# A change to a kernel

A Trainium2 kernel in raw Bass. Each change is traced through the code before it is run; then its result is given, and at the end why.

## The inputs

From the reference program:

~~~python
D_MODEL = 1024
BATCH = 1
SEQ = 256
DEPTH = 2
GRID_W = 64
MEM_LEN = 256
HEAD_DIM = 64
Q_BLOCK = 128
ROPE_THETA = 10000.0
LN_EPS = 1e-5
RMS_EPS = 1e-6
NA_HEADS = 4
NA_ROWS = 8
NA_COLS = 16
GQA_HEADS = 8
GQA_KV_HEADS = 2
GQA_GROUP = GQA_HEADS // GQA_KV_HEADS
MLA_HEADS = 4
MLA_Q_RANK = 256
MLA_KV_RANK = 128
MLA_NOPE = 64
MLA_ROPE = 32
MLA_V = 64
N_BRANCH = 3
A_WIDTH = NA_HEADS * HEAD_DIM
B_WIDTH = GQA_HEADS * HEAD_DIM
C_WIDTH = MLA_HEADS * MLA_V
IN_SPLITS = (A_WIDTH, A_WIDTH, A_WIDTH,
             B_WIDTH, GQA_KV_HEADS * HEAD_DIM, GQA_KV_HEADS * HEAD_DIM,
             MLA_Q_RANK, MLA_KV_RANK, MLA_ROPE,
             N_BRANCH * D_MODEL)
IN_COLS = sum(IN_SPLITS)
MEM_HEADS = 4
MEM_HEAD_DIM = D_MODEL // MEM_HEADS
D_FF = ((8 * D_MODEL // 3 + 127) // 128) * 128
N_EXPERTS = 8
TOP_K = 2
N_DENSE = (DEPTH + 1) // 2
N_MOE = DEPTH // 2
ALPHA = (2 * DEPTH) ** 0.25
BETA = (8 * DEPTH) ** -0.25
ATT_HEADS = D_MODEL // HEAD_DIM
MAX_REACH = 2048
def setup_inputs(seed=0):
    out = dict(first_inputs(seed))
    for name, value in second_inputs(seed + 1).items():
        if name != "x":
            out[name + "_2"] = value
    return out
def setup_inputs(seed=0):
    import zlib
    import numpy as np
    out = dict(_drawn_inputs(seed))
    spreads = {}
    factors = {'na_rpb': 2.83,
     'gqa_q_norm': 8.0,
     'gqa_k_norm': 8.0,
     'mla_q_norm': 4.377,
     'mla_kv_norm': 3.814,
     'ssm_a_re_2': 200.0,
     'ssm_glu_b_2': 8.0,
     'ssm_a_im_2': 30.76,
     'ssm_log_dt_2': 34.648,
     'ssm_b_re_2': 42.792,
     'ssm_b_im_2': 42.856,
     'ssm_c_re_2': 43.44,
     'ssm_c_im_2': 42.568}
    for name, (base, spread) in spreads.items():
        noise = np.random.default_rng([zlib.crc32(name.encode()), seed]).standard_normal(out[name].shape)
        drawn = base * np.exp(spread * noise) if base else spread * noise
        out[name] = jnp.asarray(drawn.astype(out[name].dtype))
    for name, factor in factors.items():
        out[name] = (out[name] * factor).astype(out[name].dtype)
    return out
~~~

## The kernel

This version passes the check below. Parts that the changes do not touch are left out, as marked.

~~~python
import itertools
from contextlib import ExitStack, contextmanager
import numpy as np
import concourse.bass as bass
from concourse import mybir
ALU = mybir.AluOpType
ACT = mybir.ActivationFunctionType
F32 = mybir.dt.float32
U32 = mybir.dt.uint32
AX = mybir.AxisListType
P = 128
T = 256
NT = T // P
D = 1024
KD = D // P
DEPTH = 2
GRID_W = 64
# ... lines 18 to 21 left out
NA_HEADS, NA_COLS = 4, 16
# ... lines 23 to 26 left out
D_FF = ((8 * D // 3 + 127) // 128) * 128
KF = D_FF // P
N_EXPERTS = 8
# ... lines 30 to 33 left out
Z_WIDTHS = [512, 512, 416, 512] + [512] * 6
# ... lines 35 to 43 left out
EVEN_IN, EVEN_OUT = 5120, 1536
# ... lines 45 to 52 left out
SLOT = 4096
NSLOT, ALL_SLOTS = 6, 5
HID_CHUNKS = D_FF // 256
DOWN_GROUPS = [3, 3, 3, 3, 2, 2, 2, 2, 2]
QUAD = 32
N_GROUPS, GROUP, PASSES = 2, 4, 3
LIGHT, FEW = 2 * QUAD, 3 * QUAD
SLOTS, PUT_BLOCKS = 2 * P + 2 * QUAD, 4
PASS_SLOT = (0, 2 * P, P)
PASS_HID = (0, 512, 256)
HID_ROW = 640
# ... lines 64 to 70 stand in the diff
SUM_CHUNKS = (1, 3, 5, 7)
SUM_STEP = 2
UNREAD_CHUNKS = [(0, 9)] + [(1, c) for c in range(2, HID_CHUNKS, 2)]
DOWN_TURNS = (((0, 1, 2),), ((0, 1), (2,)))
C_ID, C_COSB, C_SINB, C_COSC, C_SINC, C_COS2, C_SIN2, C_MASK = 0, 128, 192, 256, 288, 320, 336, 352
C_TIME, C_IOTA8 = 736, 992
# ... lines 77 to 80 left out
def few_slot(first, i):
    return (first + FEW_FIRST + i) % NSLOT
# ... lines 83 to 96 left out
        self.eng, self.sems = eng, sems
# ... lines 98 to 102 left out
    def at(self, name, count):
        return self.sems(name), self.value(name, count)
    def next(self, name, k=1):
        self.seen[name] = self.seen.get(name, 0) + k
        return self.at(name, self.seen[name])
# ... lines 108 to 111 left out
        before = dict(self.seen)
# ... lines 113 to 123 left out
    def __init__(self, name, n, views, filled="banks_filled", uses=0):
        self.name, self.n, self.views, self.filled = name, n, views, filled
        self.next, self.uses = 0, [uses] * n
        self.order = list(range(n))
    def emptied(self, b):
        return f"{self.name}{b}_emptied"
def program(nc, d, out, stop=None):
    ctx = ExitStack()
    with ctx:
        def sb(name, shape, dt=F32):
            return ctx.enter_context(nc.sbuf_tensor(name, shape, dt))
        sem_table = {}
        def sems(name):
# ... lines 137 to 151 stand in the diff
        stats = sb("stats", [P, NT, 2, 6])
        first_columns = sb("first_columns", [P, 2, KD])
# ... lines 154 to 156 left out
        smax = sb("smax", [P, 2, NT])
# ... lines 158 to 164 left out
        gate = sb("gate", [P, NT, N_EXPERTS + 1])
        tmp8 = sb("tmp8", [P, NT, N_EXPERTS])
        chosen = sb("chosen", [P, NT, N_EXPERTS])
        place = sb("place", [P, NT, N_EXPERTS + 1])
        most = sb("most", [P, 1])
        count_key = sb("count_key", [P, N_EXPERTS])
        ranked = sb("ranked", [P, N_EXPERTS])
        order_i = sb("order_i", [P, N_EXPERTS], U32)
        over_second = sb("over_second", [P, NT, N_EXPERTS])
        order_f = sb("order_f", [P, N_EXPERTS])
# ... lines 175 to 182 stand in the diff
        e_min = sb("e_min", [P, 2, 2, NT])
        e_sum = sb("e_sum", [P, 2, 2, NT])
# ... lines 185 to 230 left out
        few_hid = few_hid_flat.rearrange("p (b n) -> p b n", b=2)
        h_rows = att[:, 0:2048].rearrange("p (t n) -> p t n", t=NT)
        few_T = [[att[:, 2048 + k * SLOTS:2048 + (k + 1) * SLOTS] for k in range(KD)],
# ... lines 234 to 243 left out
        few_silu = head_gain[:, :].rearrange("p (b n) -> p b n", n=256)
# ... lines 245 to 299 left out
        pairs = Banks("pair", 2, pair_mem)
# ... lines 301 to 303 left out
        jobs, tiles_used = {}, [0]
        ended_in = {}
        block = ctx.enter_context(nc.Block())
# ... lines 307 to 312 stand in the diff
            return STAGES.index(stage) < n_stages
        PER_EXPERT = {"all_filled": HID_CHUNKS * 2 + 2, "all_pair0_emptied": 7, "all_pair1_emptied": 6,
                      "all_bank0_emptied": 3, "all_bank1_emptied": 3, "all_bank2_emptied": 3, "all_bank3_emptied": 2,
                      "silu_done": HID_CHUNKS}
        for s in range(ALL_SLOTS):
            PER_EXPERT[f"all{s}_landed"] = 16 * 4
            PER_EXPERT[f"all{s}_used"] = 4
        IN_FEW = {"banks_filled": 1 + N_GROUPS * (1 + HID_CHUNKS * PASSES + 3 + 4) + KD,
                  "pair0_emptied": 7, "pair1_emptied": 6, "bank0_emptied": 21, "bank1_emptied": 21,
                  "bank2_emptied": 21, "bank3_emptied": 21}
        IN_FEW_STEPS = {"picks_ready": NT * (N_GROUPS - 1), "gated_ready": N_GROUPS - 1, "few_silu_done": N_GROUPS * HID_CHUNKS * PASSES,
                        "last_half_ready": 1, "hidden_turned": N_GROUPS * HID_CHUNKS}
        @block.tensor
        def _(pe):
            L = Line(pe, sems)
# ... lines 328 to 333 stand in the diff
                ins = pe.matmul(o, lhsT, rhs, **flags)
                if slot_owed[0] is not None:
                    ins.then_inc(sems(slot_owed[0]), 1)
                    slot_owed[0] = None
                return ins
# ... lines 339 to 356 left out
            def end_late(ins, name):
                ring, b, _, use = jobs[name]
                filled["banks_filled"] += 1
                jobs[name] = (ring, b, filled["banks_filled"], use)
                end(ins)
            def end(ins, ring=banks):
                ins.then_inc(sems(ring.filled), 1)
            def emptied(name):
                ring, b, _, use = jobs[name]
                return L.at(ring.emptied(b), use)
# ... lines 367 to 390 left out
            def few_fill(loads=1):
                n = few_tiles[0]
                few_tiles[0] += 1
                s = few_slot(tiles_used[0], n)
                few_taken[s] += loads
                pe.wait_ge(*L.at(f"few{s}_landed", 16 * few_taken[s]))
                return s
            def few_pair(shared=False):
                if shared:
                    s = few_fill(2)
                    return [(s, 0), (s, SLOT // 2)]
                return [(few_fill(), 0), (few_fill(), 0)]
# ... lines 403 to 408 left out
            def product(name, lhsT, k_tiles, widths, group):
                tiles = weight_tiles(k_tiles, widths, group)
# ... lines 411 to 429 left out
            def entry(name, tname, src, widths, ready, in_halves=False):
                ahead, tiles, rows = {}, {}, set()
# ... lines 432 to 513 left out
            def heads(name, specs, filler=iter(()), steps=2, before=lambda i: None, behind=lambda i: None):
                n = len(specs)
                for i in range(n + 2):
                    filling[0] = (name, min(i, n - 1))
                    before(i)
                    if i < n:
                        qk, v, width, natural = specs[i]
# ... lines 521 to 537 left out
                    if i >= 2:
                        m = i - 2
                        qk, v, width, natural = specs[m]
# ... lines 541 to 829 left out
            def dense_ffn(name, tname):
                assert tiles_used[0] == first_ffn_tile
                outs, tiles = [], []
# ... lines 833 to 895 left out
            def first_accumulators(name):
                first = begin(pairs, (name, "A"), late=True)
# ... lines 898 to 908 left out
            def seven_rows(name, rows, sums, tokens_of, ready, each_row, last_sum=None):
                early, later = begin(pairs, (name, "A"), late=True), begin(pairs, (name, "B"), late=True)
# ... lines 911 to 1044 left out
            def few_up_pass(g, c, q, o, pair):
                for k in range(KD):
                    if c == 0 and q == 0:
                        pe.wait_ge(*emptied(("few_T", g, k)))
                    for j in range(4):
                        s, at = pair[owner(q, j)]
                        tile = weights[:, s, at + 512 * k:at + 512 * k + 512]
                        out, flow = o[QUAD * j:QUAD * j + QUAD, :], tile
                        if q == 1:
                            out = out[:, 0:256].rearrange("p (a n) -> p a n", a=2)
                            flow = tile.rearrange("p (a h n) -> p a h n", a=2, h=2)[:, :, j // 2, :]
                        ins = mm(out, few_T[g][k][:, quad_columns(q, j)], flow, start=(k == 0), stop=(k == KD - 1))
                        yield k == KD - 1, j, ins
# ... lines 1058 to 1073 left out
            def few_pass(q, steps, pair, name=None):
                (a, _), (b, _) = pair
                for last, j, ins in steps:
                    if last and a != b and (q, j) in ((1, 2), (2, 1)):
                        ins.then_inc(sems(f"few{a}_used"), 1)
                if name:
                    end_late(ins, name)
                if q and name:
# ... lines 1082 to 1095 stand in the diff
                        few_gather(1, c - 1)
                    if q == 1 and (g, c) == (0, PUT_CHUNK):
# ... lines 1098 to 1108 left out
            def few_down(g, passes):
# ... lines 1110 to 1114 left out
                for n, nk in enumerate(few_steps(g, passes)):
                    final = k0 + nk == KF
                    pe.wait_ge(*L.at("hidden_turned", HID_CHUNKS * g + (k0 + nk + 1) // 2))
                    for q in passes:
                        if q != 1:
                            pair = few_pair(shared=nk * D < SLOT)
# ... lines 1121 to 1179 left out
            def moe():
# ... lines 1181 to 1189 left out
                mm(o[:, 0:8], upper, chosen[:, 0, :], start=True, stop=True)
                mm(o[:, 8:16], ones, chosen[:, 0, :], start=True, stop=False)
# ... lines 1192 to 1201 stand in the diff
                after, L.seen = L.seen, seen
                with pe.Else():
                    for s in range(ALL_SLOTS):
                        pe.sem_inc(sems(f"all{s}_used"), 1)
                    for ring, used in zip((pairs, banks), uses):
                        for i in range(ring.n):
                            pe.wait_ge(*L.at(ring.emptied(i), used[i]))
# ... lines 1209 to 1212 left out
                    for s in range(NSLOT):
                        pe.sem_inc(sems(f"few{s}_used"), few_uses(tiles_used[0], s))
                    pe.sem_inc(sems("banks_filled"), IN_FEW["banks_filled"])
# ... lines 1216 to 1218 left out
            def ffn(l):
                if l == 0:
                    dense_ffn(("ffn", 0), ("hT", "ffn", l))
                else:
                    pe.wait_ge(*L.next("router_landed", 16))
                    o = begin(pairs, ("router", l), late=True)
                    for t in range(NT):
# ... lines 1226 to 1228 left out
                        for k in range(KD):
                            if k % 4 == 0:
                                pe.wait_ge(*emptied((("hT", "ffn", l), t, k // 4)))
# ... lines 1232 to 1235 left out
            def even():
# ... lines 1237 to 1387 left out
                tiles = []
# ... lines 1389 to 1408 left out
            def odd():
# ... lines 1410 to 1431 left out
                for c in range(2):
                    both, third = begin(pairs, ("do", c), late=True), begin(banks, ("do", c, "third"), late=True)
                    first, second, last = both[:, 0, :], both[:, 1, :], begin(banks, ("do", c, "last"), late=True)
# ... lines 1435 to 1490 left out
        def consumer(L):
            def filled(name):
                return L.at(jobs[name][0].filled, jobs[name][2])
            def bank(name):
                ring, b, _, _ = jobs[name]
                return ring.views[b], sems(ring.emptied(b))
            def emptied(name):
                ring, b, _, use = jobs[name]
                return L.at(ring.emptied(b), use)
            return filled, bank, emptied
# ... lines 1501 to 1503 left out
        def _(ve):
            L = Line(ve, sems)
            filled, bank, emptied = consumer(L)
            norms = [0]
            def link(ins):
                ins.then_inc(sems("vector_step"), 1)
                ve.wait_ge(*L.next("vector_step"))
# ... lines 1511 to 1532 left out
            def norm_slot():
                s = norms[0] % 2
                norms[0] += 1
                ve.wait_ge(*L.next(f"norm_par{s}_landed", 16))
                return norm_par[:, s, 0, :], norm_par[:, s, 1, :]
# ... lines 1538 to 1559 left out
                      .then_inc(sems("normed"), 1)
                else:
                    ve.scalar_tensor_tensor(h[:, t, :], h[:, t, :], rstd[:, t, 0:1], b, ALU.mult, ALU.add)\
                      .then_inc(sems("normed"), 1)
# ... lines 1564 to 1574 left out
                      .then_inc(sems("normed"), 1)
# ... lines 1576 to 1591 left out
                                        ALU.mult, ALU.mult).then_inc(sems("normed"), 1)
# ... lines 1593 to 1614 left out
            def mixer(l):
# ... lines 1616 to 1826 left out
                rows = hT[:, :, :].rearrange("p (r x) t -> p r x t", x=2)
# ... lines 1828 to 1852 left out
            def cross(l):
                memory = big_flat[:, 0:2048].rearrange("p (t n) -> p t n", t=NT)
                base = (first_ffn_tile + HID_CHUNKS + len(FEW_DOWN) if l else 0) + first_mem_tile
# ... lines 1856 to 1900 left out
                weight_sums(base + 6, xo_sums, 3)
                for m in range(1, MEM_HEADS):
                    store((name, "value", m), m)
# ... lines 1904 to 1909 stand in the diff
                ve.wait_ge(*emptied(("router", 1)))
                for t in range(NT):
                    ins = ve.max(top[:, t, :], logit[:, t, :])
                link(ins)
                for t in range(NT):
                    ins = ve.tensor_scalar(over_second[:, t, :], logit[:, t, :], top[:, t, 1:2], None, ALU.is_ge)
# ... lines 1916 to 1931 left out
                link(ve.memset(gate[:, :, 8:9], 0.0))
                ve.wait_ge(*filled(("counts",)))
                o, free = bank(("counts",))
# ... lines 1935 to 1941 stand in the diff
                ve.wait_ge(*filled(("places",)))
# ... lines 1943 to 1949 stand in the diff
                ranked_columns(place, rank_place)
                ve.wait_ge(*L.next("count_ready"))
# ... lines 1952 to 1969 left out
            def picks(g):
                for t in range(NT):
                    at = rank_place[:, t, :].rearrange("p (x g y) -> p g x y", x=2, g=2)[:, g, :, :]
                    first, third = pick[:, t, 0:2 * P], pick[:, t, 2 * P:SLOTS]
# ... lines 1974 to 1977 left out
                    ve.tensor_tensor(third.rearrange("p (y n) -> p y n", y=2),
                                     bc(const[:, C_TIME + 1 + LIGHT:C_TIME + 1 + FEW], 1, [P, 2, QUAD]),
                                     bc(at[:, 0, :], 2, [P, 2, QUAD]), ALU.is_equal).then_inc(sems("picks_ready"), 1)
                ve.wait_ge(*L.next("picks_ready", NT))
            def gated_picks(g):
                for t in range(NT):
# ... lines 1984 to 1988 left out
                    for copy_of in range(2):
                        own = 2 * P + (P + LIGHT) * copy_of
                        other = 2 * P + LIGHT + LIGHT * copy_of
                        o = gated[g][:, t, own:own + LIGHT].rearrange("p (y n) -> p y n", y=2)
                        ve.memset(gated[g][:, t, other:other + LIGHT], 0.0)
# ... lines 1994 to 2009 stand in the diff
                        ins = ve.transpose(dst, src)
                return ins
            def few_gathered(g, k):
                copy(("few_T", g, k), few_T[g][k], lambda o: o[:, 0:SLOTS])
# ... lines 2014 to 2016 left out
            def few_group(g):
                if g == 0:
                    few_put(0)
                    ve.wait_ge(*emptied(("few_put", 0)))
                    picks(1)
# ... lines 2022 to 2035 stand in the diff
                        if q == 1 and g == 0 and 1 <= c <= KD:
# ... lines 2037 to 2045 left out
                else:
# ... lines 2047 to 2052 left out
                    ve.tensor_copy(few_y[2][:, 512:D], o[:, 1, :]).then_inc(free, 1)
# ... lines 2054 to 2234 left out
            def rows_added_in_turn(name, par, alpha, halves=False):
                k5, k1 = d_kept
                early, early_free = bank((name, "A"))
# ... lines 2238 to 2268 left out
            def rows_added(name, par, alpha=1.0):
# ... lines 2270 to 2278 left out
                first, second = bank((name, "A"))[0], bank((name, "B"))[0]
# ... lines 2280 to 2306 left out
            def ffn(l):
                if l == 0:
                    ve.wait_ge(*filled((("hT", "ffn", l), 1, 1)))
# ... lines 2310 to 2317 stand in the diff
                            ve.wait_ge(*L.next("norm_par1_landed", 16))
                        pre_row(t, norm_par[:, 1, 0, :])
                    moe(row)
                    row(1)
                    norms[0] += 1
# ... lines 2323 to 2622 left out
        def _(act):
# ... lines 2624 to 2672 left out
            def rows(name, roots=1):
# ... lines 2674 to 2682 left out
            def crossed_chunk(name, c):
# ... lines 2684 to 2687 left out
                def gate(t, ready):
# ... lines 2689 to 2727 left out
            def mixer(l):
# ... lines 2729 to 2747 left out
                def keep(x, label):
                    gate = ("g", l, x)
# ... lines 2750 to 2851 left out
            for l in range(DEPTH):
# ... lines 2853 to 2871 left out
                if on(f"ffn{l}"):
# ... lines 2873 to 2877 left out
                    else:
# ... lines 2879 to 2881 left out
                        largest = act.value_load(most_i[0:1, 0:1], min_val=0, max_val=2 * KEY * T)
                        with act.If(largest > KEY * FEW):
                            with L.loop(N_EXPERTS, PER_EXPERT):
                                ffn_body(("ffn", l))
                        with act.Else():
                            for g in range(N_GROUPS):
                                for c in range(HID_CHUNKS):
# ... lines 2889 to 2896 stand in the diff
                act.wait_ge(*L.next("biases_set"))
                time = const[:, C_TIME:C_TIME + T]
                def turns(b):
# ... lines 2900 to 2904 left out
                    act.activation(S, C, ACT.Identity, bias=bias_values[:, 0:1]).then_inc(sems("turns_ready"), 1)
# ... lines 2906 to 2924 left out
                for t in range(NT):
                    row_root(t)
                    act.wait_ge(*L.at("normed", NT * 6 + 1 + 2 * t))
# ... lines 2928 to 2957 left out
                for f in range(4):
                    ins = act.activation(e_sig[:, f, :], o[:, f // 2, f % 2 * T:(f % 2 + 1) * T], ACT.Sigmoid,
                                         bias=ssm_cols[:, 1, f:f + 1])
# ... lines 2961 to 2984 left out
            if on("odd"):
                def opened(c):
                    g = odd_T[:, 4 * c:4 * c + 4, :]
                    act.activation(g, g, ACT.Silu).then_inc(sems("pool_gates_open"), 1)
                tiles = [("dz", 2), ("dz", 3)] + [("dgT", c) for c in range(4)]
                for i, name in enumerate(tiles):
                    if i:
                        act.wait_ge(*emptied(tiles[i - 1]))
# ... lines 2993 to 2995 left out
                act.wait_ge(*emptied(tiles[-1]))
# ... lines 2997 to 3010 left out
                act.activation(rstd[:, 1, 0:1], rstd[:, 1, 2:3], ACT.Sqrt, scale=1.0 / D, bias=rstd[:, 1, 1:2])\
                   .then_inc(sems("root_ready"), 1)
        @block.gpsimd
# ... lines 3014 to 3026 stand in the diff
                    gp.wait_ge(*L.at("rows_embedded", 1))
                    gp.wait_ge(*L.at("normed", NT * (n - 1) + (n == 8)))
                gp.dma_start(norm_par[:, n % 2, :, :].rearrange("p a n -> p (a n)"),
                             d["norms"][n:n + 1, :].to_broadcast([P, 2 * D])).then_inc(sems(f"norm_par{n % 2}_landed"), 16)
            gp.wait_ge(*L.next("const_landed", 16))
            gp.dma_start(router_w[:, :, :], d["router"].rearrange("p (k n) -> p k n", n=N_EXPERTS))\
              .then_inc(sems("router_landed"), 16)
            gp.dma_start(ssm_par[:, :, :], d["ssm_par"].rearrange("p (c j) -> p c j", c=3))\
              .then_inc(sems("ssm_par_landed"), 16)
            for l in range(DEPTH):
                if on(f"mix{l}"):
                    if l:
                        gp.wait_ge(*L.at("normed", NT * 2))
# ... lines 3040 to 3047 stand in the diff
                        for hh in range(2):
                            gp.dma_start(bias[:, hh, :, :], d["bias"][l, 2 * m + hh].rearrange("p (t k) -> p t k", t=NT))\
                              .then_inc(sems(f"bias{hh}_landed"), 16)
                if on(f"mem{l}"):
# ... lines 3052 to 3068 stand in the diff
                    gp.wait_ge(*L.next("pool_step"))
                def rotate(t):
                    for name in ("eq", "ek"):
                        for c in range(2):
                            gp.wait_ge(*emptied((name, c, t)))
# ... lines 3074 to 3083 left out
                    gp.tensor_tensor(x2, x2, t2, ALU.add).then_inc(sems("e_rotated"), 1)
                    gp.wait_ge(*L.next("e_rotated"))
                for b in range(SSM_TILES // 2):
                    S, C = sinT[:, b % 2, :, :], cosT[:, b % 2, :, :]
                    gp.wait_ge(*L.next("scans_ready"))
                    if b >= 2:
                        gp.wait_ge(*L.next("states_used"))
                    gp.tensor_tensor(ta, C, scanned[:, 1, :, :], ALU.mult)
                    gp.tensor_tensor(tb, S, scanned[:, 0, :, :], ALU.mult).then_inc(sems("pool_step"), 1)
                    gp.wait_ge(*L.next("pool_step"))
                    gp.tensor_tensor(ssm_state[b % 2][:, 1, :, :], ta, tb, ALU.add).then_inc(sems("im_ready"), 1)
                    gp.wait_ge(*L.next("im_ready"))
                    if b in (5, 6):
                        rotate(b - 5)
            if on("odd"):
# ... lines 3099 to 3108 stand in the diff
                i = n[0]
                n[0] += 1
                s = i % NSLOT
                if s in lent:
                    sp.wait_ge(*L.at(f"few{s}_used", lent.pop(s)))
                into(s, i // NSLOT, src, width)
            def load_all(i, src, width):
                s = i % ALL_SLOTS
                sp.wait_ge(*L.at(f"all{s}_used", i // ALL_SLOTS + 1))
                sp.dma_start(weights[:, s, 0:width], src).then_inc(sems(f"all{s}_landed"), 16)
            def into(s, before, src, width):
                if before:
                    sp.wait_ge(*L.at(f"slot{s}_used", before))
                sp.dma_start(weights[:, s, 0:width], src).then_inc(sems(f"slot{s}_landed"), 16)
# ... lines 3123 to 3132 left out
            def few_loads(first):
                taken = [0] * NSLOT
                fill = 0
                for g in range(N_GROUPS):
                    mine = [2 * g, 2 * g + 1, 4 + 2 * g, 5 + 2 * g]
                    parts = [("moe_up", 4096 * c, 4096, pair) for c in range(HID_CHUNKS) for pair in range(2)]
                    for passes in DOWN_TURNS[g]:
                        steps = few_steps(g, passes)
# ... lines 3141 to 3150 stand in the diff
                                if taken[s]:
                                    sp.wait_ge(*L.at(f"few{s}_used", taken[s]))
                                else:
                                    sp.wait_ge(*L.at(f"slot{s}_used", sum(j % NSLOT == s for j in range(first))))
                            sp.dma_start(weights[:, s, into:into + width], src).then_inc(sems(f"few{s}_landed"), 16)
                            if width == SLOT or into:
# ... lines 3157 to 3159 left out
            def token_row(t):
                sp.dma_start(h[:, t, :], d["x"][t * P:(t + 1) * P, :]).then_inc(sems(f"x{t}_landed"), 16)
            half = KD // 2 * Z_WIDTHS[0]
            token_row(0)
            sp.dma_start(const[:, C_ID:C_ID + P], d["const"][:, C_ID:C_ID + P]).then_inc(sems("ident_landed"), 16)
            sp.dma_start(weights[:, 0, 0:half], d["w_in"][0][:, 0:half]).then_inc(sems("half_tile_landed"), 16)
# ... lines 3166 to 3168 left out
            sp.dma_start(weights[:, 0, half:2 * half], d["w_in"][0][:, half:2 * half]).then_inc(sems("slot0_landed"), 16)
            n[0] += 1
            for l in range(DEPTH):
                if on(f"mix{l}"):
                    parts = weight_tiles(KD, Z_WIDTHS, KD)
                    for c, _, nk, w, off in parts[:4]:
                        if (l, c) != (0, 0):
                            load(d["w_in"][l][:, off:off + nk * w], nk * w)
                        if (l, c) == (0, 1):
                            sp.dma_start(const[:, P:C_END], d["const"][:, P:C_END]).then_inc(sems("const_landed"), 16)
# ... lines 3179 to 3192 left out
                if on(f"ffn{l}"):
                    if l == 0:
                        for src, width in expert(d["ffn_up"][0], d["ffn_down"][0], FEW_DOWN):
# ... lines 3196 to 3201 stand in the diff
                        sp.wait_ge(*L.next("count_ready"))
                        largest = sp.value_load(most_i[0:1, 0:1], min_val=0, max_val=2 * KEY * T)
# ... lines 3204 to 3209 stand in the diff
                                for i, (src, width) in enumerate(expert(up, down, DOWN_GROUPS)):
                                    load_all(i, src, width)
                        with sp.Else():
                            for _ in loads:
                                pass
                        lent.update((s, few_uses(first, s)) for s in range(NSLOT))
# ... lines 3216 to 3230 left out
            rows = out.rearrange("a (t p) n -> p (a t) n", p=P)
            parts = ((0, 0, D), (1, 0, D // 2), (1, D // 2, D))
            for t, a, z in parts:
                sp.wait_ge(*L.next("rows_done"))
                sp.dma_start(rows[:, t, a:z], h[:, t, a:z]).then_inc(sems("out_stored"), 16)
            sp.wait_ge(sems("out_stored"), 16 * len(parts))
# ... lines 3237 to 3239 left out
    out, at = np.empty((P, k // P * n), w.dtype), 0
    starts = [sum(widths[:c]) for c in range(len(widths))]
    for c, k0, nk, width, off in weight_tiles(k // P, widths, group):
# ... lines 3243 to 3249 left out
def _window_index():
    rows = T // GRID_W
    r, c = np.arange(T) // GRID_W, np.arange(T) % GRID_W
    first = np.clip(c - NA_COLS // 2, 0, GRID_W - NA_COLS)
# ... lines 3254 to 3269 left out
    for at, rot in ((C_COSB, HD), (C_COSC, ROPE_C)):
# ... lines 3271 to 3296 left out
def _layout(i):
# ... lines 3298 to 3301 left out
    norms = [(a["emb_ln_g"], a["emb_ln_b"])]
# ... lines 3303 to 3369 left out
~~~

## The check

Each version is built for the chip and then run in the instruction-level simulator with its race detector on. The run must end, and the outputs must be finite and agree with the reference within bounds. A version can fail by a data race, a semaphore race, a deadlock, NaN or inf, wrong values, a read of memory that it has not written, or a refusal by the build. The simulator fills memory that was never written with NaN and refuses most reads of bytes that still belong to an earlier tile.

## Change 1, to the kernel above

~~~diff
--- before.py
+++ after.py
@@ -64,7 +64,9 @@
 KEY = 8
 FEW_DOWN = [4, 4, 4, 4, 4, 2]
 LAST_DOWN = [4, 4, 4, 4, 2, 2, 2]
-FEW_FILLS = N_GROUPS * (GROUP * (HID_CHUNKS + len(FEW_DOWN) - 1) + 2)
+EARLY = 2
+EARLY_AT = 2048
+FEW_FILLS = N_GROUPS * (GROUP * (HID_CHUNKS + len(FEW_DOWN) - 1) + 2) - EARLY
 FEW_FIRST = -FEW_FILLS % NSLOT
 FEW_AHEAD = GROUP
 PUT_CHUNK = HID_CHUNKS - 1
@@ -137,15 +139,20 @@
             if name not in sem_table:
                 sem_table[name] = ctx.enter_context(nc.semaphore(name))
             return sem_table[name]
-        weights = sb("weights", [P, NSLOT, SLOT])
+        big_at = NSLOT * SLOT
+        after_big = big_at + NT * EVEN_IN
+        bias_at = after_big + 2048 + 1024 + 1024
+        tiles = sb("tiles", [P, bias_at + 2048 + SLOT])
+        weights = tiles[:, 0:big_at].rearrange("p (s n) -> p s n", n=SLOT)
+        big_flat = tiles[:, big_at:after_big]
+        hT = tiles[:, after_big:after_big + 2048].rearrange("p (k t) -> p k t", t=T)
+        prob, probT, bias = [tiles[:, at:at + 1024].rearrange("p (b t n) -> p b t n", b=2, t=NT)
+                             for at in (after_big + 2048, after_big + 3072, bias_at)]
+        gate_tokens = tiles[:, bias_at + 1024:bias_at + 2048]
+        norm_par = tiles[:, bias_at + 2048:bias_at + 2048 + SLOT].rearrange("p (s a n) -> p s a n", s=2, a=2)
+        early_at = [bias_at, big_at + EARLY_AT]
         h = sb("h", [P, NT, D])
-        hT = sb("hT", [P, KD, T])
-        big_flat = sb("big", [P, NT * EVEN_IN])
         att = sb("att", [P, 6144])
-        prob = sb("prob", [P, 2, NT, T])
-        probT = sb("probT", [P, 2, NT, T])
-        bias = sb("bias", [P, 2, NT, T])
-        norm_par = sb("norm_par", [P, 2, 2, D])
         head_gain = sb("head_gain", [P, 1024])
         const = sb("const", [P, C_END])
         k_rope = sb("k_rope", [P, NT, ROPE_C])
@@ -175,8 +182,9 @@
         rank_place = sb("rank_place", [P, NT, N_EXPERTS])
         rank_gate = sb("rank_gate", [P, NT, N_EXPERTS])
         bias_values = sb("bias_values", [P, 3])
-        gate_tokens = sb("gate_tokens", [P, 1024])
-        most_i = sb("most_i", [P, 1], mybir.dt.int32)
+        moe_i = sb("moe_i", [P, 4], mybir.dt.int32)
+        most_i, where_i, other_i = moe_i[:, 0:1], moe_i[:, 1:3], moe_i[:, 3:4]
+        class_key, first_bonus = gate[:, 0, 0:N_EXPERTS], gate[:, 1, 0:N_EXPERTS]
         ssm_par = sb("ssm_par", [P, 3, SSM_TILES])
         ssm_s = sb("ssm_s", [P, 16, SSM_TILES])
         ssm_cols = sb("ssm_cols", [P, 2, 4])
@@ -307,6 +315,7 @@
         first_mem_tile = len(Z_WIDTHS) + 2 + 3 + 2
         first_ffn_tile = first_mem_tile + 4 + 4
         first_odd_tile = first_ffn_tile + HID_CHUNKS + len(FEW_DOWN) + len(Z_WIDTHS) + 2 + 3 + 2 + 4 + 4 + 8 + 1 + 2 + 2 + 2
+        first_moe_tile = first_ffn_tile + HID_CHUNKS + len(FEW_DOWN) + len(Z_WIDTHS) + 2 + 3 + 2 + 8
         STAGES = ["emb", "mix0", "mem0", "ffn0", "mix1", "mem1", "ffn1", "even", "odd"]
         n_stages = len(STAGES) if stop is None else STAGES.index(stop) + 1
         def on(stage):
@@ -328,6 +337,7 @@
             filled = {"banks_filled": 0, "all_filled": 0}
             few_tiles, few_taken = [0], [0] * NSLOT
             all_tiles = [0]
+            first_at = []
             slot_owed = [None]
             filling = [None]
             def mm(o, lhsT, rhs, **flags):
@@ -1082,14 +1092,41 @@
                     slot_owed[0] = f"few{b}_used"
                 elif q:
                     ins.then_inc(sems(f"few{b}_used"), 1)
+            def first_expert_rows(c, k, where):
+                base = few_slot(tiles_used[0], 3 * c + 1) * SLOT + 512 * k
+                return tiles[:, base:base + early_at[0] - few_slot(tiles_used[0], 1) * SLOT + 512][:, bass.ds(where, 512)]
+            def few_early_pass(c, q, o, s, other):
+                w = QUAD if q == 1 else 2 * QUAD
+                for k in range(KD):
+                    if c == 0 and q == 0:
+                        pe.wait_ge(*emptied(("few_T", 0, k)))
+                    for x in range(2):
+                        tile = weights[:, s, 512 * k:512 * k + 512] if x else first_expert_rows(c, k, first_at[q // 2])
+                        at = PASS_SLOT[q] + w * x
+                        ins = mm(o[w * x:w * x + w, :], few_T[0][k][:, at:at + w], tile, start=(k == 0), stop=(k == KD - 1))
+                        if (q, k, x) == (2, KD - 1, 0):
+                            ins.then_inc(sems(f"few{other}_used"), 1)
+                end_late(ins, ("few_up", 0, c, q))
+                if q:
+                    slot_owed[0] = f"few{s}_used"
             def few_up(g, c):
-                pair = few_pair()
+                early = g == 0 and c < EARLY
+                if early:
+                    pe.wait_ge(*L.at(f"early{c}_landed", 16))
+                    mine, other = few_fill(), few_fill()
+                else:
+                    pair = few_pair()
                 for q in range(PASSES):
-                    if q == 2:
+                    if q == 2 and early:
+                        mine = few_fill()
+                    elif q == 2:
                         pair = few_pair()
                     name = ("few_up", g, c, q)
                     o = begin(banks, name, late=True)
-                    few_pass(q, few_up_pass(g, c, q, o, pair), pair, name)
+                    if early:
+                        few_early_pass(c, q, o, mine, other)
+                    else:
+                        few_pass(q, few_up_pass(g, c, q, o, pair), pair, name)
                     if q == 0 and (g, c) == (0, 0):
                         few_put(0)
                     if q == 1 and g == 0 and 1 <= c <= KD:
@@ -1192,10 +1229,15 @@
                 end(mm(o[:, 8:16], upper, chosen[:, 1, :], start=False, stop=True))
                 unread_products(6)
                 largest = few_gather_all(0)
+                assert early_at[0] - early_at[1] == SLOT * (few_slot(tiles_used[0], 1) - few_slot(tiles_used[0], 4))
                 start = counts()
                 seen, uses = dict(L.seen), [list(ring.uses) for ring in (pairs, banks)]
                 pairs.next = banks.next = 0
                 with pe.If(largest <= KEY * FEW):
+                    pe.wait_ge(*L.next("where_ready"))
+                    for i in range(2):
+                        first_at.append(pe.value_load(where_i[0:1, i:i + 1], min_val=0, max_val=early_at[0]
+                                                      - few_slot(tiles_used[0], 1) * SLOT))
                     few_group(0)
                     few_group(1)
                     few_last_sums_ended()
@@ -1904,6 +1946,9 @@
                 rows_added_in_turn(("xo", l), norm_slot(), ALPHA, True)
             def route():
                 ve.memset(ones, 1.0)
+                link(ve.tensor_scalar(first_bonus, const[:, C_IOTA8:C_IOTA8 + 8], 0.0, 0.5, ALU.is_equal, ALU.mult))
+                ve.scalar_tensor_tensor(first_bonus, const[:, C_IOTA8:C_IOTA8 + 8], -1.0 / 16, first_bonus,
+                                        ALU.mult, ALU.add)
                 ve.wait_ge(*filled(("router", 1)))
                 o, free = bank(("router", 1))
                 ve.tensor_copy(logit[:, :, :], o[:, 0, 0:NT * 8].rearrange("p (t n) -> p t n", t=NT)).then_inc(free, 1)
@@ -1935,7 +1980,12 @@
                 ve.scalar_tensor_tensor(count_key[:, :], o[:, 0:8], float(KEY), iota8, ALU.mult, ALU.subtract).then_inc(free, 1)
                 ve.wait_ge(*emptied(("counts",)))
                 link(ve.max(ranked[:, :], count_key[:, :]))
-                ve.max_index(order_i[:, :], ranked[:, :], count_key[:, :]).then_inc(sems("order_ready"), 1)
+                link(ve.scalar_tensor_tensor(class_key, count_key[:, :], ranked[:, 3:4], first_bonus,
+                                             ALU.is_ge, ALU.add))
+                link(ve.max(order_f[:, :], class_key))
+                ve.max_index(order_i[:, :], order_f[:, :], class_key).then_inc(sems("order_ready"), 1)
+                ve.wait_ge(*L.next("order_ready"))
+                ve.tensor_tensor(other_i[:, :], order_i[:, 0:1], order_i[:, 4:5], ALU.add).then_inc(sems("other_ready"), 1)
                 link(ve.tensor_scalar(most[:, :], ranked[:, 4:5], float(KEY * (FEW - LIGHT)), ranked[:, 0:1], ALU.add, ALU.max))
                 ve.tensor_copy(most_i[:, :], most[:, :]).then_inc(sems("count_ready"), 1)
                 ve.wait_ge(*L.next("chosen_ready"))
@@ -1943,7 +1993,6 @@
                 o, free = bank(("places",))
                 ve.tensor_tensor(place[:, :, 0:8], o[:, 0:16].rearrange("p (t n) -> p t n", t=NT), chosen[:, :, :],
                                  ALU.mult).then_inc(free, 1)
-                ve.wait_ge(*L.next("order_ready"))
                 link(ve.tensor_copy(order_f[:, :], order_i[:, :]))
                 link(ve.tensor_tensor(by_rank[:, :, :], bc(order_f[:, :], 2, [P, 8, 8]), bc(iota8, 1, [P, 8, 8]), ALU.is_equal))
                 ve.wait_ge(*emptied(("places",)))
@@ -1994,16 +2043,17 @@
                         ins = ve.tensor_tensor(o, third, bc(at[:, 0, :], 2, [P, 2, QUAD]), ALU.mult)
                 ins.then_inc(sems("gated_ready"), 1)
                 L.passed("gated_ready")
-            def few_turned(c, q):
-                for j in range(4):
+            def few_turned(c, q, early=False):
+                for j in range(2 if early else 4):
                     rows = slice(QUAD * j, QUAD * j + QUAD)
                     for r in range(4):
-                        if q == 1:
+                        if q == 1 and not early:
                             cols = slice(PASS_HID[q] + QUAD * r, PASS_HID[q] + QUAD * r + QUAD)
                             at = (2 * c + j // 2) * SLOTS + PASS_SLOT[q] + QUAD * (j % 2)
                             src, dst = few_hid[rows, c % 2, cols], few_hidT[QUAD * r:QUAD * r + QUAD, at:at + QUAD]
                         else:
-                            src = few_hid[rows, c % 2, PASS_HID[q]:PASS_HID[q] + 2 * P]\
+                            at = PASS_HID[2 if early else q]
+                            src = few_hid[rows, c % 2, at:at + 2 * P]\
                                 .rearrange("p (a r n) -> p a r n", a=2, r=4)[:, :, r, :]
                             dst = few_hidT[QUAD * r:QUAD * r + QUAD, 2 * c * SLOTS:2 * (c + 1) * SLOTS]\
                                 .rearrange("p (a n) -> p a n", a=2)[:, :, PASS_SLOT[q] + QUAD * j:PASS_SLOT[q] + QUAD * j + QUAD]
@@ -2022,14 +2072,15 @@
                     gated_picks(1)
                 for c in range(HID_CHUNKS):
                     for q in range(PASSES):
-                        w = P if q == 1 else 2 * P
+                        early = q == 1 and g == 0 and c < EARLY
+                        w, rows, at = (2 * P, 2 * QUAD, PASS_HID[2]) if early else (P if q == 1 else 2 * P, P, PASS_HID[q])
                         ve.wait_ge(*L.next("few_silu_done"))
                         ve.wait_ge(*filled(("few_up", g, c, q)))
                         o, free = bank(("few_up", g, c, q))
-                        ve.tensor_tensor(few_hid[:, c % 2, PASS_HID[q]:PASS_HID[q] + w],
-                                         few_silu[:, (PASSES * c + q) % 4, 0:w], o[:, w:2 * w], ALU.mult).then_inc(free, 1)
+                        ve.tensor_tensor(few_hid[0:rows, c % 2, at:at + w], few_silu[0:rows, (PASSES * c + q) % 4, 0:w],
+                                         o[0:rows, w:2 * w], ALU.mult).then_inc(free, 1)
                         ve.wait_ge(*emptied(("few_up", g, c, q)))
-                        ins = few_turned(c, q)
+                        ins = few_turned(c, q, early)
                         if q == PASSES - 1:
                             ins.then_inc(sems("hidden_turned"), 1)
                             L.passed("hidden_turned")
@@ -2310,8 +2361,11 @@
                     link(ve.tensor_scalar(h[:, :, :], h[:, :, :], ALPHA, None, ALU.mult))
                     dense_ffn(("ffn", 0))
                 else:
-                    after = norm_slot()
+                    after = [norm_par[:, norms[0] % 2, i, :] for i in range(2)]
+                    norms[0] += 1
                     def row(t, between=lambda: None):
+                        if t == 0:
+                            ve.wait_ge(*L.next("norm_par0_landed", 16))
                         row_norm(t, *after)
                         between()
                         if t == 0:
@@ -2889,8 +2943,9 @@
                                     for q in range(PASSES):
                                         act.wait_ge(*filled(("few_up", g, c, q)))
                                         o, _ = bank(("few_up", g, c, q))
-                                        w = P if q == 1 else 2 * P
-                                        act.activation(few_silu[:, (PASSES * c + q) % 4, 0:w], o[:, 0:w], ACT.Silu)\
+                                        early = q == 1 and g == 0 and c < EARLY
+                                        w, used = (2 * P, 2 * QUAD) if early else (P if q == 1 else 2 * P, P)
+                                        act.activation(few_silu[0:used, (PASSES * c + q) % 4, 0:w], o[0:used, 0:w], ACT.Silu)\
                                            .then_inc(sems("few_silu_done"), 1)
             if on("even"):
                 tau = ssm_s[:, 4, :]
@@ -3014,13 +3069,20 @@
         def _(gp):
             L = Line(gp, sems)
             filled, bank, emptied = consumer(L)
-            norms = [0]
             gp.memset(bias_values[:, 0:1], ROUND)
             gp.memset(bias_values[:, 2:3], RMS_EPS)
             gp.memset(bias_values[:, 1:2], TURN / 4).then_inc(sems("biases_set"), 1)
-            def norm_params():
-                n = norms[0]
-                norms[0] += 1
+            def first_expert_at():
+                span = float(early_at[0] - few_slot(first_moe_tile, 1) * SLOT)
+                gp.wait_ge(*L.next("order_ready"))
+                gp.tensor_copy(smax[:, 0, 0:1], order_i[:, 0:1]).then_inc(sems("pool_step"), 1)
+                gp.wait_ge(*L.next("pool_step"))
+                gp.tensor_scalar(smax[:, 1, 0:1], smax[:, 0, 0:1], 0.0, span, ALU.is_equal, ALU.mult)
+                gp.tensor_scalar(smax[:, 1, 1:2], smax[:, 0, 0:1], 0.0, span, ALU.is_gt, ALU.mult)\
+                  .then_inc(sems("pool_step"), 1)
+                gp.wait_ge(*L.next("pool_step"))
+                gp.tensor_copy(where_i[:, :], smax[:, 1, :]).then_inc(sems("where_ready"), 1)
+            def norm_params(n):
                 if n >= 10:
                     gp.wait_ge(*L.at("row_summed", NT))
                 elif n >= 2:
@@ -3040,8 +3102,8 @@
                     gp.dma_start(head_gain[:, :], d["head_gain"][l:l + 1, :].to_broadcast([P, 1024]))\
                       .then_inc(sems("head_gain_landed"), 16)
                     if l == 0:
-                        norm_params()
-                        norm_params()
+                        norm_params(0)
+                        norm_params(1)
                     for m in range(PAIRS_A):
                         if m or l:
                             gp.wait_ge(*emptied((("m", l - (m == 0)), "score", (m - 1) % PAIRS_A)))
@@ -3052,17 +3114,22 @@
                     gp.wait_ge(*L.at("merged", 4 * (l + 1)))
                     gp.dma_start(big_flat[:, 0:2048].rearrange("p (t n) -> p t n", t=NT),
                                  d["mem"].rearrange("(t p) n -> p t n", p=P)).then_inc(sems("mem_landed"), 16)
-                    norm_params()
-                    norm_params()
+                    norm_params(5 if l else 2)
+                    if l == 0:
+                        norm_params(3)
                 if on(f"ffn{l}"):
-                    norm_params()
+                    norm_params(7 if l else 4)
+                    if l:
+                        first_expert_at()
+                        gp.wait_ge(*filled(("few_up", 0, 0, PASSES - 1)))
+                        norm_params(6)
             if on("even"):
                 gp.wait_ge(*L.at("normed", NT * 6 + 1))
                 gp.dma_start(att[:, 2048:4096], d["ssm_w"]).then_inc(sems("ssm_w_landed"), 16)
                 gp.dma_start(ssm_cols[:, :, :], d["ssm_vec"].rearrange("p (c k) -> p c k", c=2))\
                   .then_inc(sems("ssm_vec_landed"), 16)
-                norm_params()
-                norm_params()
+                norm_params(8)
+                norm_params(9)
                 ta, tb = pool_tmp
                 def stepped(ins):
                     ins.then_inc(sems("pool_step"), 1)
@@ -3099,10 +3166,11 @@
                 gp.wait_ge(*L.at("row_summed", NT))
                 gp.dma_start(att[:, 4096:6144], d["window"]).then_inc(sems("window_landed"), 16)
                 gp.dma_start(pool_scale[:, :], d["pool_scale"]).then_inc(sems("pool_scale_landed"), 16)
-                norm_params()
+                norm_params(10)
         @block.sync
         def _(sp):
             L = Line(sp, sems)
+            filled, bank, emptied = consumer(L)
             n = [0]
             lent = {}
             def load(src, width):
@@ -3141,10 +3209,14 @@
                         parts += [("moe_down", D * sum(steps[:n]), D * nk, pair) for n, nk in enumerate(steps)
                                   for pair in range(2) if 2 * pair in passes]
                     for name, at, width, pair in parts:
-                        for x in (2 * pair, 2 * pair + 1):
-                            if name == "moe_up" and at == 0:
+                        early = g == 0 and name == "moe_up" and at < EARLY * SLOT
+                        for x in ((1, 0), (3,))[pair] if early else (2 * pair, 2 * pair + 1):
+                            if name == "moe_up" and at == (EARLY * SLOT if g == 0 and x in (0, 2) else 0):
                                 mine[x] = sp.value_load(order_i[0:1, mine[x]:mine[x] + 1], min_val=0, max_val=N_EXPERTS - 1)
-                            src = d[name][bass.ds(mine[x], 1)].rearrange("e p n -> p (e n)")[:, at:at + width]
+                            if early and (at, x) == (0, 0):
+                                sp.wait_ge(*L.next("other_ready"))
+                                other = sp.value_load(other_i[0:1, 0:1], min_val=0, max_val=N_EXPERTS - 1)
+                            src = d[name][bass.ds(other if early and x == 0 else mine[x], 1)].rearrange("e p n -> p (e n)")[:, at:at + width]
                             s = few_slot(first, fill)
                             into = SLOT // 2 if width < SLOT and x % 2 else 0
                             if into == 0:
@@ -3196,6 +3268,13 @@
                             load(src, width)
                     else:
                         first = n[0]
+                        assert first == first_moe_tile
+                        sp.wait_ge(*L.at("normed", NT * 5))
+                        sp.dma_start(tiles[:, early_at[0]:early_at[0] + SLOT], d["moe_up"][0][:, 0:SLOT])\
+                          .then_inc(sems("early0_landed"), 16)
+                        sp.wait_ge(*filled((("xo", l), 5)))
+                        sp.dma_start(tiles[:, early_at[1]:early_at[1] + SLOT], d["moe_up"][0][:, SLOT:2 * SLOT])\
+                          .then_inc(sems("early1_landed"), 16)
                         sp.wait_ge(*L.next("order_ready"))
                         loads = few_loads(first)
                         ahead = [next(loads) for _ in range(FEW_AHEAD)]
@@ -3204,6 +3283,8 @@
                         with sp.If(largest > KEY * FEW):
                             for s in ahead:
                                 sp.wait_ge(*L.at(f"few{s}_landed", 16))
+                            for i in range(EARLY):
+                                sp.wait_ge(*L.at(f"early{i}_landed", 16))
                             with L.loop(N_EXPERTS, PER_EXPERT) as ex:
                                 up = d["moe_up"][bass.ds(ex, 1)].rearrange("e p n -> p (e n)")
                                 down = d["moe_down"][bass.ds(ex, 1)].rearrange("e p n -> p (e n)")
~~~

### Trace

1. Hunks in order.
- Constants: `EARLY`, `EARLY_AT`; `FEW_FILLS` falls by 2.
- `tiles` replaces `weights`, `hT`, `big`, `prob`, `probT`, `bias`, `gate_tokens`, `norm_par`.
- `moe_i` holds `most_i`, `where_i`, `other_i`; `class_key` and `first_bonus` alias `gate`. `first_moe_tile` is added.
- PE: `first_at`, `first_expert_rows`, `few_early_pass`, a changed `few_up`, and an offset assert with a `where_ready` wait and two register loads.
- Vector: class sort, `other_i`, the `order_ready` wait moved earlier, early pass 1 on fewer rows, `norm_par0_landed` wait moved.
- ACT: early pass 1 on fewer rows.
- Pool: `first_expert_at`; `norm_params(n)` with 6 after 7.
- SP: early loads, new fill order, waits in the all-experts branch.

2. Space and views. The old buffers sum to 24576+2048+10240+3·1024+4096+1024 = 45056 floats. The new one is 24576+10240+4096+2048+4096 = 45056. Only 12 bytes are added by `moe_i`. The view shapes match: 1024 = 2·2·256, 4096 = 2·2·1024, 2048 = 8·256. Space closes.

3. Slots. `D_FF` is 2816, so `HID_CHUNKS` is 11. Fills were 2·(4·16+2) = 132 and are now 130. Group 0 uses three fills in each of two early chunks, which accounts for exactly 2. `FEW_FIRST` = -130 % 6 = 2. `first_ffn_tile` = 17+8 = 25 and `first_moe_tile` = 25+17+25 = 67. Fills 0 to 5 take slots 3, 4, 5, 0, 1, 2. After 130 fills the position is (67+132)%6 = 67%6, so later loads line up.

4. Offsets. `big_at` = 24576. `early_at[0]` = 24576+10240+4096 = 38912 and `early_at[1]` = 26624, difference 12288 = 4096·(4-1), so the assert holds. Span is 38912-16384 = 22528. For c=0 the base is fill 1, slot 4: 16384+22528 = 38912. For c=1 it is fill 4, slot 1: 4096+22528 = 26624. The view is span+512 wide, so `bass.ds(where, 512)` stays inside at both values.

5. Expert order. Does expert 0 always stand at rank 0 or 4? `first_bonus` is 0.5 for expert 0 and -i/16 otherwise. The upper class has 1.5 or 1-i/16, at least 0.5625; the lower has 0.5 or -i/16. All eight values are distinct and the classes do not overlap. Expert 0 leads its class. The branch bounds only `ranked[:, 0:1]` to 96 tokens and `ranked[:, 4:5]` to 64, hence any order inside a class fits. `other_i` = order[0]+order[4] is the nonzero one of the two.

6. SP loads. At c=0, x=1 loads order[1], x=0 uses `other`, x=3 loads order[5]. At c=1 the registers are reused. At c=2, `at` = 8192 = `EARLY * SLOT`, and x=0 and x=2 load order[0] and order[4]. Group 1 loads all four at 0. No Python index is left in place of a register.
The first four `next(loads)` fill slots 3, 4, 5, 0, all distinct, so waiting 16 on each in the all-experts branch suffices.

7. PE passes. `few_fill()` gives mine = fill 0, other = fill 1, then mine = fill 2: the SP order. Passes 0 and 1 use `first_at[0]`, pass 2 `first_at[1]`. Pool computes (order[0]==0)·22528 and (order[0]>0)·22528. With expert 0 at rank 0, passes 0 and 1 read the early tile and pass 2 reads order[4] from other; with it at rank 4 the reverse. Both are right.
Outputs are 64 rows at 0 and 64, or 32 rows at 0 and 32, each 512 columns. The Trainium skill (PSUM page) says `first_mm` clears a bank by quadrants written; the two x groups touch different quadrants, so neither start clears the other.

8. Slot releases. Fill 0 is owed after q=1 and paid by the next `mm`. Other is released at (2, 7, 0), the last instruction that can read it. Fill 2 is paid by chunk 1's first `mm`, which of the fills needs only 3 and 4, already issued behind no later release. Fill 6 (slot 3) waits for `few3_used` 1. There is no cycle, and each fill has one release.

9. Early pass 1 on Vector and ACT. Width 256 and rows 0:64 match the PE output. `few_turned` with `early` writes columns 256+32j for both a halves, the same places as the old (2c + j//2)·320 form. `few_silu_done` and bank counts stay one per pass.
Pass 1 now stages in `few_hid` columns 256:512, which pass 2 rewrites. Could the pass 2 write pass the pass 1 transposes? They share the Vector queue, which the skill calls strict FIFO, and the VectorE page says the next op waits for the pipe to drain; its warning concerns read-after-write. The preceding pass 1 write was confirmed by `emptied`. This is a write after read with no semaphore, a small residual.

10. Early tile 0 covers `bias`, `gate_tokens` and exactly `norm_par` slot 0 (38912+2048 to +4096). SP waits `normed` NT·5, so norms 0 to 4 are done, the last user of slot 0 among them. Norm 6 is loaded after `filled(("few_up", 0, 0, PASSES - 1))`, beyond chunk 0's last read. Norm 5 and norm 7 use slot 1. Vector's fourth `norm_par0_landed` wait meets loads 0, 2, 4, 6.
In the all-experts path PE raises `banks_filled` itself, so Pool is freed. The uses of `gate_tokens` are left out.

11. Early tile 1 covers `big_flat[2048:6144]`, after `(("xo", l), 5)` is filled. The placement of `few_hidT` and the readers in cross attention are left out; whether they touch this range before chunk 1 ends cannot be shown. SP has already issued every load up to tile 67, so this wait holds none of them back.

12. `gate` alias. `first_bonus` must survive from the start of `route` to `class_key`, and gate values must be written afterwards. Printed between is only `ve.memset(gate[:, :, 8:9], 0.0)`, another column. Lines 1916 to 1931 and 1952 to 1969 are left out. Each new Vector dependence in `route` has a `link` or the `order_ready` wait; the second bonus write precedes later linked instructions on the same queue.

13. Pool. `smax` is written after `order_ready`, past cross attention on the Vector queue. Copy and compares are separated by `pool_step` waits. The two compares share one increment; each core works its own 16 partitions in turn, so the second implies the first. Operands are all SBUF, and 22528 is exact. `where_i` and `most_i` are different words. PE waits `where_ready` before `value_load`, and `early{c}_landed` before reading.

14. Weighing. No printed line gives a certain fault: slots, offsets, expert ranks, releases and semaphore counts agree. The riskiest new access is the PE read of the early tile over `norm_par` slot 0, closed by the `filled(("few_up", 0, 0, PASSES - 1))` wait before `norm_params(6)`. What stays open is overlap with left-out users of `big_flat`, `gate_tokens` or `gate`. The forecast is a pass, with a data race as the leading alternative.

Verdict before the run: it passes the check (chance of passing: 75 in 100).

### Result

The version failed with a data race.

~~~text
RaceCondition: Single-core race (core 0)
WRITE(tiles) without proper synchronization with prior op READ(tiles) which is DVE instruction #985, but this WRITE is only synchronized with DVE instructions through #984.
Prior Instruction I-10925 : DVE StreamTranspose wait:S[bank1_emptied]>=43 out=[dt.float32@tiles_set+24832:[[45056, 32], [320, 2], [1, 32]]] in=[dt.float32@tiles_set+31872:[[45056, 32], [128, 2], [1, 32]]] 
Current Instruction I-10935 : DVE TensorTensor wait:S[banks_filled]>=397 out=[dt.float32@tiles_set+31872:[[45056, 128], [1, 256]]] in=[dt.float32@head_gain_set+512:[[1024, 128], [1, 256]], dt.float32@bank2_set+256:[[512, 128], [1, 256]]] op=AluOpType.mult  update:S[bank2_emptied]++1
~~~

## Trying a fix

Step 9 found it: DVE #985, I-10925, is the first early pass 1 transpose, which reads `few_hid` at 31872, and pass 2's product, I-10935, writes 256 columns there with no wait that covers the transpose. A completion wait after those transposes is needed; columns 512:640 are too narrow for staging 256.

~~~diff
--- before.py
+++ after.py
@@ -2082,4 +2082,7 @@
                         ve.wait_ge(*emptied(("few_up", g, c, q)))
                         ins = few_turned(c, q, early)
+                        if early:
+                            ins.then_inc(sems("early_turned"), 1)
+                            ve.wait_ge(sems("early_turned"), c + 1)
                         if q == PASSES - 1:
                             ins.then_inc(sems("hidden_turned"), 1)
~~~

The last early transpose raises `early_turned`, and Vector waits for it before pass 2 overwrites the staging columns. Both early chunks are covered, with counts 1 and 2. A separate semaphore leaves the left-out branch accounting of `vector_step` alone and needs no counterpart in the all-experts branch. The cost is one more semaphore. The main remaining risk is a later race on the aliased early tiles, which this stop could have hidden. Chance of passing: 85 in 100.

The patched version passed the check.

The run confirms the missing wait and shows no second fault behind it in the simulator; the patched version was not run on a chip. The patch cures the fault and keeps the whole change. It gives up Vector's freedom to start later work while the transposes of these two passes finish. The same wait placed just before pass 2's multiply would also order the pair; it was not run.

## Why change 1 failed

The rule that decides the case is the checker's: for these two Vector instructions, the write after the read needs a wait on the completion of the reader or of a later Vector compute instruction, or an explicit drain between them. The `emptied` wait stands ahead of the transposes and covers Vector instructions only through the multiply before them. In the passing kernel the passes of a chunk used disjoint columns, and a block `c % 2` came round again only after further `emptied` waits.

On a chip the reported pair looks harmless by the VectorE page's model. The last transpose reads quadrant 1 and writes quadrant 3, while the multiply reads SBUF and writes in quadrant 0. The multiply is therefore held until all earlier Vector instructions finish (not run).

The trace in hindsight. Step 9 found the exact pair, then closed the question with strict FIFO and the drain, calling it "a small residual".

Two things were assumed there. One was that queue order satisfies the race detector. The other was that the drain holds every next op, although the VectorE page adds that an op which is not held starts earlier. The printed Vector code orders many of its same-engine dependences with `link`, an `emptied` wait or a wait on a named semaphore such as `order_ready`. In the printed lines between chunk 0's early transposes and its next multiply only `few_silu_done` and `filled` are awaited. The page's held rule was not applied. It would have spoken to the chip, not to the checker.

Step 14 then dropped the pair and ranked the `norm_par` slot 0 read as riskiest. It claimed that no printed line gives a certain fault, yet the wait is missing on every run that takes the few branch. The patched version passed with the `norm_par` lines unchanged.

The slot, offset and rank counts in steps 2 to 7 recount correctly.

To carry over. When a change moves a staging write into columns that another pass of the same loop uses, find the completion wait on the last reader or on a later compute instruction of its queue, or an explicit drain between the two. The checker in this case does not accept order on the Vector queue alone for a write after a read, and a semaphore on the instruction before the reader does not cover the reader.
